# A change to a kernel

A Trainium2 kernel in Tile. Each change is traced through the code before it is run; then its result is given, and at the end why.

## The inputs

From the reference program:

~~~python
D_MODEL = 2048
BATCH = 1
SEQ = 512
DEPTH = 1
GRID_W = 64
MIX_WIDTH = D_MODEL
MLA_HEADS = 8
MLA_NOPE = 128
MLA_ROPE = 64
MLA_V = 128
MLA_Q_RANK = 512
MLA_KV_RANK = 256
ROPE_THETA = 10000.0
NA_HEADS = 8
NA_HEAD_DIM = 128
NA_ROWS_MAX = 8
NA_COLS = 16
D_FF = 4 * D_MODEL
Q_BLOCK = 128
NORM_EPS = 1e-6
MLA_WIDTH = MLA_HEADS * MLA_V
NA_WIDTH = NA_HEADS * NA_HEAD_DIM
MLA_QK = MLA_NOPE + MLA_ROPE
IN_COLS = MLA_Q_RANK + MLA_KV_RANK + MLA_ROPE + 3 * NA_WIDTH
kernel_name = "hybrid_mla_natten_sqrelu_block"
_drawn_inputs = setup_inputs
def setup_inputs(seed: int = 0) -> dict:
    key = jax.random.key(seed)
    ks = jax.random.split(key, 20)
    f32 = jnp.float32
    def nrm(k, shape, scale):
        return jax.random.normal(k, shape, f32) * scale
    def gain(k, n):
        return 1.0 + 0.02 * jax.random.normal(k, (DEPTH, n), f32)
    return {
        "x": jax.random.normal(ks[0], (BATCH, SEQ, D_MODEL), f32),
        "attn_norm_g": gain(ks[1], D_MODEL),
        "w_in": nrm(ks[2], (DEPTH, D_MODEL, IN_COLS), D_MODEL ** -0.5),
        "q_norm_g": gain(ks[3], MLA_Q_RANK),
        "w_uq": nrm(ks[4], (DEPTH, MLA_Q_RANK, MLA_HEADS * MLA_QK), MLA_Q_RANK ** -0.5),
        "kv_norm_g": gain(ks[5], MLA_KV_RANK),
        "w_ukv": nrm(ks[6], (DEPTH, MLA_KV_RANK, MLA_HEADS * (MLA_NOPE + MLA_V)), MLA_KV_RANK ** -0.5),
        "na_rpb": nrm(ks[7], (DEPTH, NA_HEADS, 2 * NA_ROWS_MAX - 1, 2 * NA_COLS - 1), 0.5),
        "mla_out_norm_g": gain(ks[8], MLA_WIDTH),
        "na_out_norm_g": gain(ks[9], NA_WIDTH),
        "w_out": nrm(ks[10], (DEPTH, MIX_WIDTH, D_MODEL), MIX_WIDTH ** -0.5),
        "mlp_norm_g": gain(ks[11], D_MODEL),
        "w_ff1": nrm(ks[12], (DEPTH, D_MODEL, D_FF), D_MODEL ** -0.5),
        "w_ff2": nrm(ks[13], (DEPTH, D_FF, D_MODEL), (1.5 * D_FF) ** -0.5),
        "final_norm_g": 1.0 + 0.02 * jax.random.normal(ks[14], (D_MODEL,), f32),
    }
def setup_inputs(seed=0):
    import zlib
    import numpy as np
    out = dict(_drawn_inputs(seed))
    spreads = {}
    factors = {'q_norm_g': 5.861,
     'kv_norm_g': 3.314,
     'mla_out_norm_g': 5.713,
     'na_out_norm_g': 5.424,
     'mlp_norm_g': 4.31,
     'final_norm_g': 2.8}
    for name, (base, spread) in spreads.items():
        noise = np.random.default_rng([zlib.crc32(name.encode()), seed]).standard_normal(out[name].shape)
        drawn = base * np.exp(spread * noise) if base else spread * noise
        out[name] = __import__('jax').numpy.asarray(drawn.astype(out[name].dtype))
    for name, factor in factors.items():
        out[name] = (out[name] * factor).astype(out[name].dtype)
    return out
~~~

## The kernel

This version passes the check below. Parts that the changes do not touch are left out, as marked.

~~~python
from contextlib import ExitStack
import numpy as np
import concourse.bass as bass
import concourse.tile as tile
from concourse import mybir
from concourse.masks import make_identity
from concourse._compat import with_exitstack
F32 = mybir.dt.float32
F32R = mybir.dt.float32r
AF = mybir.ActivationFunctionType
ALU = mybir.AluOpType
AX = mybir.AxisListType
PSUM = bass.MemoryType.PSUM
P = 128
D = 2048
S = 512
NM = S // P
DFF = 8192
QR, KVR, RP = 512, 256, 64
NCC = QR + KVR + RP
H = 8
QK = 192
EPS = 1e-6
MLA_SCALE = QK ** -0.5
NA_SCALE = 128 ** -0.5
UNIT = 1024
CH = [512] + [1024] * 7 + [512]
NSP = 3
G_MLP, G_Q, G_KV, G_A, G_N, G_IN, G_END = 0, 16, 20, 22, 30, 38, 54
@with_exitstack
def block_kernel(ctx, tc, x, xT, w_c, w_ckv, w_qkv, w_uqn, w_uqr, w_ukv, rpb, gcols, w_out, w_ff1, w_ff2, w_ff2s, g_fin,
                 cs, mask, out):
    nc = tc.nc
    KD = D // P
    stacks = {}
    def open_pool(name, bufs=1, **kw):
        e = ExitStack()
        p = e.enter_context(tc.tile_pool(name=name, bufs=bufs, **kw))
        stacks[name] = e
        return p
    def close_pool(name):
        stacks.pop(name).close()
    const = open_pool("const", side="left")
    wp = open_pool("wp", side="left")
    ps_mm = open_pool("ps_mm", space=PSUM)
    ps_ax = open_pool("ps_ax", space=PSUM)
    def mmt(name):
        return ps_mm.tile([P, 512], F32, name=name, tag="mm", bufs=4)
    def sct(name):
        return ps_ax.tile([P, 512], F32, name=name, tag="sc", bufs=2)
    def trt(name):
        return ps_ax.tile([P, 512], F32, name=name, tag="tr", bufs=1)
    def pvt(name):
        return ps_ax.tile([P, 512], F32, name=name, tag="pv", bufs=1)
    def raw_unit(src, name):
        n = src.shape[-1]
        raw = wp.tile([P, UNIT], F32, name=name + "r", tag="raw", bufs=3)
        nc.sync.dma_start(out=raw[:, :n], in_=src)
        return raw[:, :n]
    def unit_bufs(name):
        return [wp.tile([P, UNIT], F32R, name=f"{name}{t}", tag=t, bufs=4) for t in ("hi", "lo")]
    def unit(src, k, name):
        raw = raw_unit(src, name)
        n = src.shape[-1]
        u = [t[:, :n] for t in unit_bufs(name)]
        split(u[0], u[1], raw)
        return [t.rearrange("p (k n) -> p k n", k=k) for t in u]
    def split(hi, lo, src, scale=None):
        if scale is None:
            i = nc.scalar.copy(hi, src)
            nc.vector.tensor_tensor(out=lo, in0=src, in1=hi.bitcast(F32), op=ALU.subtract)
        else:
            i = nc.scalar.activation(hi, src, AF.Copy, scale=scale)
            nc.vector.scalar_tensor_tensor(out=lo, in0=src, scalar=scale, in1=hi.bitcast(F32),
                                           op0=ALU.mult, op1=ALU.subtract)
        return i
    def mm3(ps, a, b, first, last):
        (ah, al), (bh, bl) = a, b
        nc.tensor.matmul(ps, ah, bh, start=first, stop=False)
        nc.tensor.matmul(ps, ah, bl, start=False, stop=False)
        nc.tensor.matmul(ps, al, bh, start=False, stop=last)
    def scaled_copy(i, dst, src, scale):
        if i % 2 == 0:
            nc.scalar.activation(dst, src, AF.Copy, scale=scale)
        else:
            nc.vector.tensor_scalar(out=dst, in0=src, scalar1=scale, scalar2=None, op0=ALU.mult)
    def pair(u, k, cs_):
        return tuple(t[:, k, cs_] for t in u)
    ident = const.tile([P, P], F32, name="ident")
    make_identity(nc, ident)
    nhalf = const.tile([P, 4], F32, name="nhalf")
    nc.gpsimd.memset(nhalf, -0.5)
    ones = const.tile([P, P], F32, name="ones")
    nc.gpsimd.memset(ones, 1.0)
    gc = const.tile([P, G_END], F32, name="gc")
    nc.scalar.dma_start(out=gc, in_=gcols)
    css = const.tile([P, 2, NM, RP // 2], F32, name="css")
    stat = const.tile([P, 96], F32, name="stat")
    def rstd(dst, ss, n, cnt):
        nc.vector.tensor_scalar(out=dst, in0=ss, scalar1=1.0 / n, scalar2=EPS, op0=ALU.mult, op1=ALU.add)
        nc.gpsimd.tensor_tensor(out=dst, in0=dst, in1=nhalf[:, :cnt], op=ALU.pow)
    HR = RP // 2
    KH = KD // 2
    SQ_, RQ_, SX, RX, SP, SS_ = 8, 12, 40, 4, 64, 68
    hpool = open_pool("hpool", side="right")
    AT = [[hpool.tile([P, 3, 256], F32R, name=f"AT{k}_{j}") for j in range(2)] for k in range(KH)]
    AS = [[hpool.tile([P, 4, 256], F32R, name=f"AS{k}_{j}") for j in range(2)] for k in range(KH)]
    lat = open_pool("lat", side="right")
    cn = lat.tile([P, NM, QR], F32, name="cn")
    ckn = lat.tile([P, NM, KVR + RP], F32, name="ckn")
    krd = lat.tile([P, NM, 2, RP], F32, name="krd")
    jk = lat.tile([P, QR], F32, name="jk")
    ln = open_pool("ln", side="left")
    SO = (2, 3, 0, 1)
    def lnt(name, tag, w, bufs, dt=F32):
        return ln.tile([P, w], dt, name=name, tag=tag, bufs=bufs)
    def a21t(k):
        return [lnt(f"a21_{k}_{j}", f"a21{j}", 256, 2, F32R) for j in range(2)]
    rB = ln.tile([P, S], F32, name="rB")
    ab = ln.tile([P, S], F32, name="ab")
    a21_0 = a21t(0)
    xn0 = lnt("xn0", "xn", 1024, 1)
    def load_xT(k):
        t = ln.tile([P, 4, 256], F32, name=f"xt{k}", tag="xt", bufs=4)
        for j in range(2 if k == 0 else 1):
            w = 2 if k == 0 else 4
            nc.sync.dma_start(out=t[:, j * w:(j + 1) * w], in_=xT[k].rearrange("p (b n) -> p b n", b=4)[:, j * w:(j + 1) * w])
        return t
    xt0 = load_xT(0)
    x0 = xt0[:, :2].rearrange("p b n -> p (b n)")
    nc.vector.scalar_tensor_tensor(out=ab, in0=x0, scalar=-1.0, in1=x0, op0=ALU.mult, op1=ALU.max)
    rc = mmt("rc")
    for m in range(NM):
        nc.tensor.matmul(rc[:, m:m + 1], ab[:, SO[m] * P:(SO[m] + 1) * P], ones[:, :1], start=True, stop=True)
    sg, sc_ = stat[:, SS_:SS_ + NM], stat[:, SP:SP + NM]
    nc.vector.tensor_scalar(out=sg, in0=rc[:, :NM], scalar1=1.0 / P, scalar2=1e-3, op0=ALU.mult, op1=ALU.add)
    nc.vector.reciprocal(out=sc_, in_=sg)
    def spread(name, col, order, ab):
        ps = mmt(name)
        nc.vector.tensor_tensor(out=ab.rearrange("p (m n) -> p m n", m=NM), in0=ident.unsqueeze(1).broadcast_to([P, NM, P]),
                                in1=stat[:, col:col + NM].unsqueeze(2).broadcast_to([P, NM, P]), op=ALU.mult)
        for h in range(2):
            o = order[2 * h]
            nc.tensor.matmul(ps[:, h * 256:(h + 1) * 256], ones, ab[:, o * P:o * P + 256], start=True, stop=True)
        return ps
    rt_ = spread("rbt", SP, SO, ab)
    rB3 = rB.rearrange("p (b n) -> p b n", b=2)
    pcs = [mmt(f"pc{m}") for m in range(NM)]
    pks = [(sct, sct, trt, pvt)[m](f"pk{m}")[:, :KVR + RP] for m in range(NM)]
    def TT(out, a, b, op):
        nc.vector.tensor_tensor(out=out, in0=a, in1=b, op=op)
    def sums(k, xt):
        a21, a11, a22, a12 = (xt[:, b] for b in range(4))
        TT(a22, a21, a22, ALU.add)
        TT(a21, a11, a21, ALU.subtract)
        TT(a11, a22, a11, ALU.subtract)
        TT(a12, a12, a11, ALU.subtract)
        split(AS[k][0], AS[k][1], xt)
    pend = None
    for k in range(KH):
        xt = load_xT(k) if k else xt0
        for j in range(2):
            sc = nc.vector.scalar_tensor_tensor(out=xt[:, 2 * j:2 * j + 2], in0=xt[:, 2 * j:2 * j + 2],
                                                scalar=gc[:, G_IN + k + KH * j:G_IN + k + KH * j + 1],
                                                in1=rB3 if k else rt_.rearrange("p (b n) -> p b n", b=2), op0=ALU.mult, op1=ALU.mult)
        a21 = a21t(k) if k else a21_0
        if k == 0:
            with tc.issue_after(sc.ins):
                u = unit(w_c[k, 0], 2, f"wc{k}")
                u2 = unit(w_ckv[k, 0], 2, f"wk{k}")
            sa = split(AT[k][0], AT[k][1], xt[:, 1:4])
            split(a21[0], a21[1], xt[:, 0])
            with tc.issue_after(sa.ins):
                nc.scalar.copy(rB, rt_)
        else:
            with tc.issue_after(sa.ins):
                u = unit(w_c[k, 0], 2, f"wc{k}")
                u2 = unit(w_ckv[k, 0], 2, f"wk{k}")
            split(AT[k][0], AT[k][1], xt[:, 1:4])
            split(a21[0], a21[1], xt[:, 0])
# ... lines 181 to 183 left out
        for c in ((), (0,), (1,), (2,), (3,), (4,), (5,), (6, 7))[k]:
            xn = lnt(f"xn{c}", "xn", 1024, 1) if c else xn0
            nc.sync.dma_start(out=xn, in_=x[(c // 2) * P:(c // 2 + 1) * P, (c % 2) * 1024:(c % 2 + 1) * 1024])
            with tc.issue_after(sa.ins):
                nc.scalar.activation(xn, xn, AF.Square, accum_out=stat[:, SX + c:SX + c + 1])
        for j in range(2):
            for m in range(NM):
                ms = slice(m % 2 * P, (m % 2 + 1) * P)
                if j == 0 and m > 1:
                    a = tuple(t[:, ms] for t in a21)
                else:
                    a = tuple(t[:, (2 - m // 2 if j else 0), ms] for t in AT[k])
                st, sp_ = k == 0 and j == 0, k == KH - 1 and j == 1
                mm3(pcs[m], a, pair(u, j, slice(0, QR)), st, sp_)
                mm3(pks[m], a, pair(u2, j, slice(0, KVR + RP)), st, sp_)
    sums(*pend)
    nc.scalar.dma_start(out=css, in_=cs)
# ... lines 201 to 206 left out
        scaled_copy(m, cn[:, m], pcs[m], stat[:, RX + m:RX + m + 1])
    for m in range(NM):
        scaled_copy(m + 1, ckn[:, m], pks[m], stat[:, RX + m:RX + m + 1])
    close_pool("ln")
    rt_ = spread("rhot", RX, (0, 1, 2, 3), jk)
    n_d = tc.dram_tile([P * H, S], F32, name="n_d")
    a_d = tc.dram_tile([P * H, S], F32, name="a_d")
    g_d = tc.dram_tile([8, H, 47, 8], F32, name="g_d")
    b_d = tc.dram_tile([P, H, 256], F32, name="b_d")
    cq_d = tc.dram_tile([P, NM, QR], F32, name="cq_d")
    ckv_d = tc.dram_tile([P, NM, KVR], F32, name="ckv_d")
    kr_d = tc.dram_tile([P, NM, 2 * RP], F32, name="kr_d")
    q_d, k_d, v_d = ([tc.dram_tile([P, 1024], F32, name=f"{t}_d{p}") for p in range(4)] for t in "qkv")
    for qr in range(8):
        nc.gpsimd.dma_start(out=g_d[qr], in_=rpb[:, :, 7 - qr:15 - qr])
    for ql in range(16):
        nc.gpsimd.dma_start(out=b_d[ql * 8:(ql + 1) * 8],
                            in_=g_d[:, :, 15 - ql:47 - ql, :].rearrange("q h c r -> q h (c r)"))
    def opB(nm, src):
        u = unit_bufs(nm)
        split(u[0], u[1], src)
        return [t.rearrange("p (k n) -> p k n", k=8) for t in u]
    now, tasks = [0], []
    def hook():
        now[0] += 1
        while tasks and tasks[0][0] <= now[0]:
            tasks.pop(0)[2]()
    def at(due, fn):
        tasks.append((due, len(tasks), fn))
        tasks.sort(key=lambda t: t[:2])
    def strassen_t(nm, getA, b, m1, tile, v, t2):
        def prod(ps, a, bop, first):
            for kk in range(8):
                ah, al = getA(a, kk)
                bh, bl = (t[:, kk] for t in bop)
                kw = dict(skip_group_check=True)
                nc.tensor.matmul(ps, bh, ah, start=first and kk == 0, stop=False, **kw)
                nc.tensor.matmul(ps, bh, al, start=False, stop=False, **kw)
                nc.tensor.matmul(ps, bl, ah, start=False, stop=kk == 7, **kw)
            hook()
        b11, b21, b12, b22 = b
        PX, PY, PZ = mmt(f"px{nm}")[:, :256], mmt(f"py{nm}")[:, :256], mmt(f"pz{nm}")[:, :256]
        prod(PX, "a11", opB(f"ob11{nm}", b11), True)
        u2, z5 = tile("u2", 256), tile("z5", 256)
        nc.scalar.copy(m1, PX)
        prod(PY, "a12", opB(f"ob21{nm}", b21), True)
        TT(b11, b12, b11, ALU.subtract)
        TT(t2, b22, b11, ALU.subtract)
        prod(PX, "s2", opB(f"ot2{nm}", t2), False)
        TT(v[0][:, :256], PY, m1, ALU.add)
        nc.scalar.copy(u2, PX)
        prod(PZ, "s1", opB(f"ot1{nm}", b11), True)
        nc.scalar.copy(z5, PZ)
        TT(b12, b22, b12, ALU.subtract)
        prod(PX, "s3", opB(f"ot3{nm}", b12), False)
        TT(v[1][:, 256:], PX, z5, ALU.add)
        prod(PZ, "s4", opB(f"ob22{nm}", b22), False)
        TT(v[1][:, :256], PZ, u2, ALU.add)
        TT(t2, b21, t2, ALU.subtract)
        prod(PX, "a22", opB(f"ot4{nm}", t2), False)
        return PX
    nap = open_pool("nap", side="left")
    rho = nap.tile([P, S], F32, name="rho")
    nc.vector.tensor_copy(out=rho, in_=rt_)
    HA = {"a11": (0, AT), "a12": (2, AT), "a22": (1, AT), "s3": (0, AS), "s2": (1, AS), "s4": (3, AS), "s1": (2, AS)}
    def getH(a, kk):
        b, t = HA[a]
        return tuple(w[:, b] for w in t[kk])
    def latents(step):
        if step == 0:
            for m in range(NM):
                nc.scalar.activation(jk, cn[:, m], AF.Square, accum_out=stat[:, SQ_ + m:SQ_ + m + 1])
            rstd(stat[:, RQ_:RQ_ + NM], stat[:, SQ_:SQ_ + NM], QR, NM)
        if step == 1:
            for m in range(NM):
                nc.scalar.activation(jk[:, :KVR], ckn[:, m, :KVR], AF.Square, accum_out=stat[:, 16 + m:17 + m])
            rstd(stat[:, 20:24], stat[:, 16:20], KVR, NM)
        if step == 2:
            for m in range(NM):
                nc.scalar.activation(cn[:, m], cn[:, m], AF.Copy, scale=stat[:, RQ_ + m:RQ_ + m + 1])
            nc.sync.dma_start(out=cq_d, in_=cn)
        if step == 3:
            for m in range(NM):
                c = ckn[:, m, :KVR]
                nc.scalar.activation(c, c, AF.Copy, scale=stat[:, 20 + m:21 + m])
            nc.sync.dma_start(out=ckv_d, in_=ckn[:, :, :KVR])
        if step == 4:
            kt_ = jk.rearrange("p (j m r) -> p j m r", j=4, m=NM)
            x1, x2 = ckn[:, :, KVR:KVR + HR], ckn[:, :, KVR + HR:]
            for j, (a, f) in enumerate(((x1, css[:, 0]), (x2, css[:, 1]), (x1, css[:, 1]), (x2, css[:, 0]))):
                nc.vector.tensor_tensor(out=kt_[:, j], in0=a, in1=f, op=ALU.mult)
            nc.vector.tensor_tensor(out=krd[:, :, 0, :HR], in0=kt_[:, 0], in1=kt_[:, 1], op=ALU.subtract)
            nc.vector.tensor_tensor(out=krd[:, :, 0, HR:], in0=kt_[:, 2], in1=kt_[:, 3], op=ALU.add)
            nc.scalar.copy(krd[:, :, 1], krd[:, :, 0])
            nc.sync.dma_start(out=kr_d, in_=krd.rearrange("p m d r -> p m (d r)"))
    last = {}
    def na_proj(which, p):
        i = which * 4 + p
        nm = f"_{which}{p}"
        vt = nap.tile([P, 1024], F32, name=f"nv{nm}", tag="v", bufs=2)
        b = []
        for nh in range(2):
            for kh in range(2):
                src = w_qkv[kh, 2 * i + nh]
                if nh == 0:
                    b.append(raw_unit(src, f"nb{kh}{nm}"))
                else:
                    t = nap.tile([P, UNIT], F32, name=f"nb{kh}1{nm}", tag="b1", bufs=2)
                    nc.sync.dma_start(out=t, in_=src)
                    b.append(t)
        def tile(t, w):
            return nap.tile([P, w], F32, name=f"n{t}{nm}", tag=t, bufs=1)
        v = [vt[:, h * 512:(h + 1) * 512] for h in range(2)]
        PX = strassen_t(nm, getH, b, tile("m1", 256), tile, v, tile("t2", UNIT))
        if which < 2:
            nc.scalar.copy(v[0][:, 256:], PX)
            vv = vt.rearrange("p (h n) -> p h n", h=2)
            TT(vv, vv, rho.unsqueeze(1).broadcast_to([P, 2, S]), ALU.mult)
            if p == 3:
                last[which] = vt
            else:
                nc.scalar.dma_start(out=(q_d, k_d)[which][p], in_=vt)
            return
        nc.scalar.copy(v[0][:, 256:], PX)
        def rest():
            vn = nap.tile([P, NM, 256], F32, name=f"vn{p}", tag="v", bufs=2)
            for g in range(2):
                t = sct(f"vt{p}_{g}").rearrange("p (m h d) -> p m h d", m=2, h=2)
                for mm in range(2):
                    m = 2 * g + mm
                    for h in range(2):
                        nc.tensor.transpose(t[:, mm, h], v[h][:, m * P:(m + 1) * P], ident)
                for mm in range(2):
                    m = 2 * g + mm
                    nc.scalar.activation(vn[:, m].rearrange("p (h d) -> p h d", h=2), t[:, mm], AF.Copy,
                                         scale=stat[:, RX + m:RX + m + 1])
            nc.scalar.dma_start(out=v_d[p], in_=vn.rearrange("p m d -> p (m d)"))
        at(now[0] + 2, rest)
    for j in range(5):
        at(5 + 2 * j, lambda j=j: latents(j))
    for which in (2, 0, 1):
        na_proj(which, 0)
    close_pool("lat")
    na = open_pool("na", side="left")
    ssn = na.tile([P, S], F32, name="ssn")
    pbs = [na.tile([P, w], F32, name=f"pb{i}") for i, w in enumerate((256, 384, 384, 256))]
# ... lines 353 to 364 left out
    def na_load(h):
# ... lines 366 to 368 left out
        else:
            qT, kT = (na.tile([P, S], F32, name=f"n{t}{h}", tag=f"n{t}", bufs=1) for t in "qk")
            nc.sync.dma_start(out=qT, in_=q_d[p][:, h2 * S:(h2 + 1) * S])
            nc.sync.dma_start(out=kT, in_=k_d[p][:, h2 * S:(h2 + 1) * S])
        vn = na.tile([P, NM, P], F32, name=f"nvn{h}", tag="nv", bufs=1)
        nc.sync.dma_start(out=vn, in_=v_d[p].rearrange("p (m d) -> p m d", m=NM)[:, :, h2 * P:(h2 + 1) * P])
        bt = na.tile([P, 256], F32, name=f"bt{h}", tag="bt", bufs=1)
        nc.sync.dma_start(out=bt, in_=b_d[:, h, :])
        bm = na.tile([P, 3, 256], F32, name=f"bm{h}", tag="bm", bufs=1)
# ... lines 378 to 380 left out
    def na_steps(h, t0, gap):
        d = {}
        def start():
            d["in"] = na_load(h)
        at(t0 - 3, start)
        for i in range(4):
            t = t0 + int(i * gap)
            def s1(i=i):
                _, qT, kT, vn, bm = d["in"]
                nk, k0 = nks[i], k0s[i]
                sp = sct(f"ns{h}_{i}")
                nc.tensor.matmul(sp[:, :nk], qT[:, i * P:(i + 1) * P], kT[:, k0:k0 + nk], start=True, stop=True)
                pd = pbs[i][:, doff[i]:doff[i] + nk]
                nc.vector.scalar_tensor_tensor(out=pd, in0=sp[:, :nk], scalar=NA_SCALE,
                                               in1=bm[:, bvar[i], boff[i]:boff[i] + nk], op0=ALU.mult, op1=ALU.add)
                st = na.tile([P, 3], F32, name=f"nst{h}_{i}", tag="nst", bufs=4)
                nc.vector.tensor_reduce(out=st[:, 0:1], in_=pd, axis=AX.X, op=ALU.max, negate=True)
                nc.scalar.activation(pd, pd, AF.Exp, bias=st[:, 0:1], scale=1.0, accum_out=st[:, 1:2])
                nc.vector.reciprocal(out=st[:, 2:3], in_=st[:, 1:2])
                nc.vector.tensor_scalar(out=pd, in0=pd, scalar1=st[:, 2:3], scalar2=None, op0=ALU.mult)
            def s2(i=i):
                tp = trt(f"nt{h}_{i}")
                nb = nblk[i]
                for b in range(nb):
                    nc.tensor.transpose(tp[:, b * P:(b + 1) * P], pbs[i][:, b * P:(b + 1) * P], ident)
                d[i] = na.tile([P, 384], F32, name=f"npt{h}_{i}", tag="npt", bufs=2)
                nc.scalar.copy(d[i][:, :nb * P], tp[:, :nb * P])
            def s3(i=i):
                if i == 0:
                    d["po"] = pvt(f"no{h}")
                po, nb, vn = d["po"], nblk[i], d["in"][3]
                for b in range(nb):
                    nc.tensor.matmul(po[:, i * P:(i + 1) * P], vn[:, blk0[i] + b],
                                     d[i][:, b * P:(b + 1) * P], start=(b == 0), stop=(b == nb - 1))
                if i == 3:
                    finish_head(na, po, h, G_N, ssn, n_d, "n", 1)
            at(t, s1)
            at(t + 2, s2)
            at(t + 3, s3)
    def finish_head(pool, po, h, goff, ss, dst, tag, bufs=2):
        sq = pool.tile([P, S], F32, name=f"{tag}sq{h}", tag="fsq", bufs=1)
        og = pool.tile([P, S], F32, name=f"{tag}og{h}", tag="fog", bufs=bufs)
        nc.scalar.activation(og, po, AF.Copy, scale=gc[:, goff + h:goff + h + 1])
        if h == 0:
            nc.scalar.activation(ss, po, AF.Square)
        else:
            nc.scalar.activation(sq, po, AF.Square)
            nc.gpsimd.tensor_tensor(out=ss, in0=ss, in1=sq, op=ALU.add)
        nc.scalar.dma_start(out=dst[h * P:(h + 1) * P, :], in_=og)
    def token_rstd(ss, col, name):
        t = trt(name)
        for m in range(NM):
            nc.tensor.matmul(t[:, m:m + 1], ss[:, m * P:(m + 1) * P], ones[:, :1], start=True, stop=True)
        nc.vector.tensor_scalar(out=stat[:, col:col + NM], in0=t[:, :NM], scalar1=1.0 / (H * P), scalar2=EPS, op0=ALU.mult, op1=ALU.add)
        nc.gpsimd.tensor_tensor(out=stat[:, col:col + NM], in0=stat[:, col:col + NM], in1=nhalf[:, :NM], op=ALU.pow)
    RN, RA, R2, RF = 24, 28, 32, 36
    for p in range(4):
# ... lines 438 to 440 left out
        for h2 in range(2):
            na_steps(2 * p + h2, now[0] + (5 if p < 3 else 2) + 8 * h2, 2)
    close_pool("hpool")
    qsp = open_pool("qsp", side="right")
    qst = [qsp.tile([P, S], F32R, name=f"qst{h}") for h in range(H)]
    krh = qsp.tile([P, S], F32R, name="krh")
    krl = qsp.tile([RP, S], F32R, name="krl")
    cq = [qsp.tile([P, 4, S], F32R, name=f"cq{j}") for j in range(2)]
    ckv = [qsp.tile([P, 2, S], F32R, name=f"ckv{j}") for j in range(2)]
    ln = open_pool("ln", side="left")
    cnl = []
    for j in range(2):
        t = nap.tile([P, UNIT], F32, name=f"cnl{j}", tag="b1", bufs=2)
# ... lines 454 to 456 left out
    ckn = raw_unit(ckv_d.rearrange("p m n -> p (m n)"), "cknl").rearrange("p (m n) -> p m n", m=NM)
    hook()
    hook()
    for k in range(4):
        t = mmt(f"ct{k}")
        for m in range(NM):
            nc.tensor.transpose(t[:, m * P:(m + 1) * P], cn[m][:, k * P:(k + 1) * P], ident)
        split(cq[0][:, k], cq[1][:, k], t, gc[:, G_Q + k:G_Q + k + 1])
    hook()
    for k in range(2):
        t = mmt(f"kt{k}")
        for m in range(NM):
            nc.tensor.transpose(t[:, m * P:(m + 1) * P], ckn[:, m, k * P:(k + 1) * P], ident)
        split(ckv[0][:, k], ckv[1][:, k], t, gc[:, G_KV + k:G_KV + k + 1])
    hook()
    krs = raw_unit(kr_d.rearrange("p m n -> p (m n)"), "krs").rearrange("p (m n) -> p m n", m=NM)
    t = sct("krt")
# ... lines 474 to 479 left out
        raw = raw_unit(w_uqr[g, 0], f"wr{g}")
# ... lines 481 to 483 left out
    qrn = ln.tile([P, NM, H, 2, 2, HR], F32, name="qrn")
    for m in range(NM):
# ... lines 486 to 493 left out
        for d, (f0, f1, op) in enumerate(((cb, sb_, ALU.subtract), (sb_, cb, ALU.add))):
            o = qrn[:, m, :, 0, d]
            tmp = ln.tile([P, H, HR], F32, name=f"rt{m}_{d}", tag="rt", bufs=2)
# ... lines 497 to 500 left out
    def rope_T(h):
        t = sct(f"qt{h}")
        for m in range(NM):
            nc.tensor.transpose(t[:, m * P:(m + 1) * P], qrn[:, m, h].rearrange("p e d r -> p (e d r)"), ident)
        nc.scalar.copy(qst[h], t)
        lo = qst[h][RP:]
        nc.vector.tensor_tensor(out=lo, in0=t[RP:], in1=lo.bitcast(F32), op=ALU.subtract)
    RN, RA, R2, RF = 24, 28, 32, 36
    atq = open_pool("atq", side="right")
    def mla_weights(p):
        uq = unit(w_uqn[0, p], 4, f"wq{p}")
        return uq, unit(w_ukv[0, p], 2, f"wk{p}")
    def mla_qk(h, uq, u):
# ... lines 514 to 517 left out
        qq = [atq.tile([P, S], F32R, name=f"mqs{h}_{j}", tag=f"mq{j}", bufs=2) for j in range(2)]
# ... lines 519 to 522 left out
        kk = [atq.tile([P, S], F32R, name=f"mks{h}_{j}", tag=f"mk{j}", bufs=2) for j in range(2)]
        split(kk[0], kk[1], pk)
        return qq, kk
    def mla_v(p, u):
        v = [atq.tile([P, NM, 256], F32R, name=f"mv{p}_{j}", tag=f"mv{j}", bufs=2) for j in range(2)]
        for m in range(NM):
            pv_ = mmt(f"mvp{p}_{m}")
            for k in range(2):
                mm3(pv_[:, :256].rearrange("p (h c) -> p h c", h=2), tuple(c[:, k, m * P:(m + 1) * P] for c in ckv),
                    tuple(t[:, k].rearrange("p (h c) -> p h c", h=2)[:, :, 128:] for t in u), k == 0, k == 1)
            split(v[0][:, m], v[1][:, m], pv_[:, :256])
        return v
    def mla_attn(p, h2, q, k, v):
        h = 2 * p + h2
        po = pvt(f"mo{h}")
        for half in range(2):
            pT = [att.tile([P, NM, 256], F32R, name=f"mpt{h}_{half}_{j}", tag=f"mpt{j}", bufs=2) for j in range(2)]
            for qh in range(2):
# ... lines 541 to 546 left out
                st = att.tile([P, 4], F32, name=f"mst{h}_{i}", tag="mst", bufs=6)
                nc.vector.reduce_max(out=st[:, 0:1], in_=sp, axis=AX.X)
                nc.vector.tensor_scalar(out=st[:, 1:2], in0=st[:, 0:1], scalar1=-MLA_SCALE, scalar2=None, op0=ALU.mult)
                pb = att.tile([P, S], F32, name=f"mp{h}_{i}", tag="mp", bufs=3)
# ... lines 551 to 563 left out
    def mla_proj(h):
        p = h // 2
        if h % 2 == 0:
            wts[p] = mla_weights(p)
        qks[h] = mla_qk(h, *wts[p])
        if h % 2 == 0:
            vs[p] = mla_v(p, wts[p][1])
# ... lines 571 to 584 left out
    ssa = att.tile([P, S], F32, name="ssa")
# ... lines 586 to 590 left out
    def iot(name):
        return [iop.tile([P, UNIT], F32R, name=f"{name}_{j}", tag=f"io{j}", bufs=4) for j in range(2)]
    def load_T(src, i, name):
        t = [v.rearrange("p (k n) -> p k n", k=2) for v in iot(f"{name}{i}")]
        raw = wp.tile([P, UNIT], F32, name=f"{name}{i}r", tag="raw", bufs=3)
        rv = raw.rearrange("p (k n) -> p k n", k=2)
        nc.sync.dma_start(out=rv, in_=src.rearrange("(h p) n -> p h n", p=P)[:, 2 * i:2 * i + 2, :])
        split(t[0], t[1], rv)
        return t
    def out_half(aT, koff, n, evac, after=None, before=None):
        ps = [mmt(f"wo{koff}_{n}_{m}") for m in range(NM)]
        for g in range(4):
            u = unit(w_out[koff // 2 + g, n], 2, f"wo{koff}_{n}_{g}")
            for j in range(2):
                k = 2 * g + j
                for m in range(NM):
                    mm3(ps[m], tuple(t[:, j, m * P:(m + 1) * P] for t in aT[g]), pair(u, j, slice(0, 512)), k == 0, k == H - 1)
            if after is not None:
                after(g)
        if before is not None:
            before()
        for m in range(NM):
            evac(m, ps[m])
    aT = []
    xp0 = open_pool("xp0", side="left")
    X = [[xp0.tile([P, 512], F32, name=f"X0_{m}") for m in range(NM)]]
    nT = [load_T(n_d, i, "nT") for i in range(4)]
    def load_X(n):
        for m in range(NM):
            nc.sync.dma_start(out=X[n][m], in_=x[m * P:(m + 1) * P, n * 512:(n + 1) * 512])
    def swap_pools():
        token_rstd(ssa, RA, "ra")
        for name in ("att", "atq", "qsp"):
            close_pool(name)
        xpool = open_pool("xpool", side="left")
        X.extend([xpool.tile([P, 512], F32, name=f"X{n}_{m}") for m in range(NM)] for n in range(1, 4))
    for n in range(4):
        load_X(n)
        def ev(m, ps, n=n):
            xs = X[n][m]
            nc.vector.scalar_tensor_tensor(out=xs, in0=ps, scalar=stat[:, RN + m:RN + m + 1], in1=xs, op0=ALU.mult, op1=ALU.add)
        out_half(nT, 8, n, ev, (lambda g: aT.append(load_T(a_d, g, "aT"))) if n == 3 else None, swap_pools if n == 0 else None)
    ops1 = open_pool("ops1", side="right")
    hrp = open_pool("hrp", side="right")
    hr = hrp.tile([P, 8, S], F32, name="hr")
    hs_ = [hrp.tile([P, S], F32, name=f"hs{m}") for m in range(NM)]
    x_d = [tc.dram_tile([S, 512], F32, name=f"x_d{n}") for n in range(4)]
    ssx = const.tile([P, NM, 4], F32, name="ssx")
    ST = 48
    A = {k: [None, None] for k in ("a11", "a12", "a22", "s1", "s2", "s3", "s4")}
    def opt(pool, nm, g):
        if pool is iop:
            A[nm][g] = [v.rearrange("p (k n) -> p k n", k=4) for v in iot(f"{nm}_{g}")]
        else:
            A[nm][g] = [pool.tile([P, 4, 256], F32R, name=f"{nm}_{g}_{j}") for j in range(2)]
        return A[nm][g]
    def mix(n, t, pools, pool4):
        g = n % 2
        gks = [gc[:, G_MLP + 4 * n + j:G_MLP + 4 * n + j + 1] for j in range(4)]
        lo_, hi_ = hr[:, 4 * g:4 * g + 4, :256], hr[:, 4 * g:4 * g + 4, 256:]
        if n < 2:
            for j in range(4):
                nc.scalar.activation(hr[:, 4 * g + j], t[j], AF.Copy, scale=gks[j])
            o = opt(pools, "a11", g)
            split(o[0], o[1], lo_)
            TT(lo_, lo_, hi_, ALU.subtract)
            o = opt(pools, "s3", g)
            split(o[0], o[1], lo_)
            return None
        o = opt(pools, "a12", g)
        for j in range(4):
            split(o[0][:, j], o[1][:, j], t[j][:, :256], gks[j])
        for j in range(4):
            nc.vector.scalar_tensor_tensor(out=lo_[:, j], in0=t[j][:, 256:], scalar=gks[j], in1=lo_[:, j],
                                           op0=ALU.mult, op1=ALU.subtract)
        o = opt(pools, "s2", g)
        split(o[0], o[1], lo_)
        for j in range(4):
            nc.vector.scalar_tensor_tensor(out=hi_[:, j], in0=t[j][:, 256:], scalar=gks[j], in1=hi_[:, j],
                                           op0=ALU.mult, op1=ALU.add)
        o = opt(pools, "s1", g)
        split(o[0], o[1], hi_)
        for j in range(4):
            nc.vector.scalar_tensor_tensor(out=lo_[:, j], in0=t[j][:, :256], scalar=gks[j], in1=lo_[:, j],
                                           op0=ALU.mult, op1=ALU.subtract)
        o = opt(pool4, "s4", g)
        split(o[0], o[1], lo_)
        def rest(pool):
            o = opt(pool, "a22", g)
            for j in range(4):
                split(o[0][:, j], o[1][:, j], t[j][:, 256:], gks[j])
        return rest
    for n in range(4):
        def ev(m, ps, n=n):
            xs = X[n][m]
            nc.vector.scalar_tensor_tensor(out=xs, in0=ps, scalar=stat[:, RA + m:RA + m + 1], in1=xs, op0=ALU.mult, op1=ALU.add)
        out_half(aT, 0, n, ev)
        if n == 3:
            first = [iop.tile([P, UNIT], F32, name=f"b{kh}1_0", tag=f"io{kh}", bufs=4) for kh in range(2)]
            for kh in range(2):
                nc.sync.dma_start(out=first[kh], in_=w_ff1[kh, 1])
        hs = hs_
        for m in range(NM):
# ... lines 694 to 702 left out
        for j in range(4):
            b = (sct, trt, sct, pvt)[j](f"ht{n}_{j}")
            for m in range(NM):
                nc.tensor.transpose(b[:, m * P:(m + 1) * P], hs[m][:, j * P:(j + 1) * P], ident)
            t.append(b)
        if n == 3:
            close_pool("xpool")
            close_pool("xp0")
            rk = open_pool("rk", side="left")
        rest = mix(n, t, *((ops1, ops1) if n < 3 else (iop, rk)))
        if n == 2:
            rest(ops1)
        for m in range(NM):
            jk = hs[m]
            nc.scalar.activation(jk, hs[m], AF.Square, accum_out=ssx[:, m, n:n + 1])
    close_pool("hrp")
    vp = open_pool("vp", side="right")
    rest(vp)
    R2 = 32
    es = stat[:, ST + 8:ST + 8 + NM]
    nc.vector.reciprocal(out=es, in_=stat[:, ST:ST + NM])
    nc.vector.tensor_scalar(out=es, in0=es, scalar1=EPS, scalar2=None, op0=ALU.mult)
    nc.vector.reduce_sum(out=stat[:, R2:R2 + NM], in_=ssx, axis=AX.X)
    nc.vector.scalar_tensor_tensor(out=stat[:, R2:R2 + NM], in0=stat[:, R2:R2 + NM], scalar=1.0 / D, in1=es, op0=ALU.mult, op1=ALU.add)
    nc.vector.reciprocal(out=stat[:, R2:R2 + NM], in_=stat[:, R2:R2 + NM])
    NC_ = len(CH)
    home = [(c, q) for c in range(NC_) for q in range(CH[c] // 256)]
    f_d = [[tc.dram_tile([P, UNIT], F32, name=f"f_d{c}_{q}") for q in range(CH[c] // 256)] for c in range(NC_)]
    s_d = [[tc.dram_tile([P, UNIT], F32, name=f"s_d{c}_{q}") for q in range(CH[c] // 256)] for c in range(NC_)]
    def strassen(c):
        return 0 < c < NC_ - 1
    def blk(i, kh, nh):
        if nh == 0:
            return raw_unit(w_ff1[kh, 2 * i], f"b{kh}0_{i}")
        if i == 0:
            return first[kh]
        b = rk.tile([P, UNIT], F32, name=f"b{kh}1_{i}", tag=f"b{kh}1", bufs=2)
        nc.sync.dma_start(out=b, in_=w_ff1[kh, 2 * i + 1])
        return b
    def sb(pool, nm, i, w, bufs):
        return pool.tile([P, w], F32, name=f"{nm}_{i}", tag=nm, bufs=bufs)
    def getA(a, kk):
        return tuple(t[:, kk % 4] for t in A[a][kk // 4])
    def ff1_pair(i):
        b = [blk(i, kh, nh) for nh in range(2) for kh in range(2)]
        vt = sb(vp, "v", i, UNIT, 2)
        v = [vt[:, h * 512:(h + 1) * 512] for h in range(2)]
        t2 = sb(rk, "t2", i, UNIT, 1) if i else wp.tile([P, UNIT], F32, name="t2_0", tag="raw", bufs=3)
        PX = strassen_t(f"_{i}", getA, b, sb(rk, "m1", i, 256, 1), lambda t, w: sb(rk, t, i, w, 1), v, t2)
        nc.scalar.activation(v[0][:, 256:], PX, AF.Relu)
        for h in (1, 0):
            nc.scalar.activation(v[h], v[h], AF.Relu)
            nc.scalar.activation(v[h], v[h], AF.Square)
        c, q = home[i]
        nc.scalar.dma_start(out=f_d[c][q], in_=vt)
        if strassen(c):
            a11, a21, a12, a22 = (vt[:, j * 256:(j + 1) * 256] for j in range(4))
            st = sb(vp, "sv", i, UNIT, 2)
            s1, s2, s3, s4 = (st[:, j * 256:(j + 1) * 256] for j in range(4))
            TT(s1, a21, a22, ALU.add)
            TT(s3, a11, a21, ALU.subtract)
            TT(s2, s1, a11, ALU.subtract)
            TT(s4, a12, s2, ALU.subtract)
            nc.sync.dma_start(out=s_d[c][q], in_=st)
    for i in range(DFF // 256):
        ff1_pair(i)
    close_pool("rk")
    close_pool("vp")
    close_pool("ops1")
    fpool = open_pool("fpool", side="left")
    fsp = open_pool("fsp", side="left")
    sfp = open_pool("sfp", side="right")
    SF = [sfp.tile([P, 8, 2, 256], F32, name=f"SF{th}") for th in range(2)]
    def sf(m, n):
        return SF[m // 2][:, 2 * n:2 * n + 2, m % 2, :]
    F, SS = {}, {}
    def load_f(c, q):
        if q == 0:
            F[c] = []
        name = f"fa{c}_{q}"
        if c % 2 == 0:
            t = iot(name)
        else:
            t = [fpool.tile([P, UNIT], F32R, name=f"{name}_{j}", tag=f"f{j}", bufs=4) for j in range(2)]
        if c == 0:
            raw = raw_unit(f_d[c][q], name)
        else:
            raw = fsp.tile([P, UNIT], F32, name=name + "r", tag="fr", bufs=2)
            nc.sync.dma_start(out=raw, in_=f_d[c][q])
        split(t[0], t[1], raw)
        F[c].append([v.rearrange("p (b n) -> p b n", b=4) for v in t])
    def load_s(c, q):
        if q == 0:
            SS[c] = []
        raw = fsp.tile([P, UNIT], F32, name=f"sr{c}_{q}", tag="fr", bufs=2)
        nc.sync.dma_start(out=raw, in_=s_d[c][q])
        t = [fsp.tile([P, UNIT], F32R, name=f"fs{c}_{q}_{j}", tag=f"fs{q}{j}", bufs=1) for j in range(2)]
        split(t[0], t[1], raw)
        SS[c].append([v.rearrange("p (b n) -> p b n", b=4) for v in t])
    def fk(c, k, m):
        nk = CH[c] // 256
        b = 2 * (k // nk) + m // 2
        return tuple(x[:, b, m % 2 * P:(m % 2 + 1) * P] for x in F[c][k % nk])
    nf2 = [0]
    def f2t(name):
        i = nf2[0] % 8
        nf2[0] += 1
        return mmt(name) if i < 4 else (sct, sct, trt, pvt)[i - 4](name)
    def half(ap):
        return ap.rearrange("p (b n) -> p b n", b=2)
    def plain(c, n, k0, hook):
        ps = [f2t(f"f2_{c}_{n}_{m}") for m in range(NM)]
        ng = CH[c] // 256
        for g in range(ng):
            u = unit(w_ff2[k0 // 256 + g, n], 2, f"w2_{c}_{n}_{g}")
            hook()
            for j in range(2):
                k = 2 * g + j
                for m in range(NM):
                    mm3(ps[m], fk(c, k, m), pair(u, j, slice(0, 512)), k == 0, k == 2 * ng - 1)
        for m in range(NM):
            if c == 0:
                nc.scalar.copy(sf(m, n), half(ps[m]))
            else:
                TT(sf(m, n), half(ps[m]), sf(m, n), ALU.add)
    BLK = {"a11": 0, "a21": 1, "a12": 2, "a22": 3, "s1": 0, "s2": 1, "s3": 2, "s4": 3}
    def sprod(ps, c, a, b, first):
        kw = dict(skip_group_check=True)
        src = (F if a[0] == "a" else SS)[c]
        for mm in range(2):
            o = ps[:, mm, :]
            for kk in range(4):
                ah, al = (t[:, BLK[a], mm * P:(mm + 1) * P] for t in src[kk])
                bh, bl = (t[:, kk] for t in b)
                nc.tensor.matmul(o, ah, bh, start=first and kk == 0 and mm == 0, stop=False, **kw)
                nc.tensor.matmul(o, ah, bl, start=False, stop=False, **kw)
                nc.tensor.matmul(o, al, bh, start=False, stop=kk == 3, **kw)
    def sacc(ps, th, nb):
        TT(SF[th][:, nb], ps, SF[th][:, nb], ALU.add)
    def spair(c, j, hook):
        nm = f"{c}_{j}"
        kg = 2 * (c - 1)
        def ld(kh, nh):
            src = w_ff2s[kg + kh, 2 * j + nh]
            if nh == 0:
                return raw_unit(src, f"sb{kh}0_{nm}")
            b = fsp.tile([P, UNIT], F32, name=f"sb{kh}1_{nm}", tag=f"sb{kh}1", bufs=2)
            nc.sync.dma_start(out=b, in_=src)
            return b
        def opS(k, src):
            u = unit_bufs(f"{k}_{nm}")
            split(u[0], u[1], src)
            return [t.rearrange("p (k n) -> p k n", k=4) for t in u]
        b11, b21, b12, b22 = ld(0, 0), ld(1, 0), ld(0, 1), ld(1, 1)
        PX, PY, PZ = (half(f2t(f"s{x}{nm}")) for x in "xyz")
        t2 = fsp.tile([P, UNIT], F32, name=f"st2_{nm}", tag="st2", bufs=1)
        n1, n2 = 2 * j, 2 * j + 1
        sprod(PX, c, "a11", opS("sb11", b11), True)
        sacc(PX, 0, n1)
        sprod(PY, c, "a12", opS("sb21", b21), True)
        sacc(PY, 0, n1)
        TT(b11, b12, b11, ALU.subtract)
        TT(t2, b22, b11, ALU.subtract)
        hook()
        sprod(PX, c, "s2", opS("st2", t2), False)
        sacc(PX, 0, n2)
        sprod(PZ, c, "s1", opS("st1", b11), True)
        sacc(PZ, 1, n2)
        TT(b12, b22, b12, ALU.subtract)
        sprod(PX, c, "s3", opS("st3", b12), False)
        sacc(PX, 1, n2)
        hook()
        sprod(PZ, c, "s4", opS("sb22", b22), False)
        sacc(PZ, 0, n2)
        TT(t2, b21, t2, ALU.subtract)
        sprod(PX, c, "a22", opS("st4", t2), False)
        sacc(PX, 1, n1)
    def no_hook():
        pass
# ... lines 882 to 884 left out
    for c in range(NC_ - 1):
        nf = [(load_f, c + 1, q) for q in range(CH[c + 1] // 256)]
        ns_ = [(load_s, c + 1, q) for q in range(4)] if strassen(c + 1) else []
        def pop(lst):
            if lst:
                f, *a = lst.pop(0)
                f(*a)
# ... lines 892 to 895 left out
        def late():
            for _ in range(2):
                pop(todo)
        for n in range(NSP if strassen(c) else 0, 4):
            plain(c, n, k0, late)
        while todo:
# ... lines 902 to 905 left out
    gF = lpool.tile([P, D], F32, name="gF")
    nc.scalar.dma_start(out=gF, in_=g_fin.partition_broadcast(P))
    us = {}
    for n in range(4):
        for g in range(2):
            src = w_ff2[k0 // 256 + g, n]
            if n == 1:
                raw = raw_unit(src, f"wl{n}_{g}")
                u = iot(f"wl{n}_{g}")
                split(u[0], u[1], raw)
                us[n, g] = [t.rearrange("p (k n) -> p k n", k=2) for t in u]
                continue
            if n > 1:
                us[n, g] = unit(src, 2, f"wl{n}_{g}")
                continue
            raw = raw_unit(src, f"wl{n}_{g}")
            u = [lpool.tile([P, 2, 512], F32R, name=f"wl{n}_{g}_{j}") for j in range(2)]
            split(u[0].rearrange("p k n -> p (k n)"), u[1].rearrange("p k n -> p (k n)"), raw)
            us[n, g] = u
    RF = 36
    def load_x1(m):
        xs = [lpool.tile([P, 512], F32, name=f"xf{m}_{n}", tag="xf", bufs=16) for n in range(4)]
        for n in range(4):
            nc.sync.dma_start(out=xs[n], in_=x_d[n][m * P:(m + 1) * P, :])
        return xs
    def add_sf(m, xs):
        for n in range(4):
            nc.vector.scalar_tensor_tensor(out=half(xs[n]), in0=sf(m, n), scalar=stat[:, R2 + m:R2 + m + 1],
                                           in1=half(xs[n]), op0=ALU.mult, op1=ALU.add)
    xfs = [load_x1(m) for m in range(NM)]
    add_sf(0, xfs[0])
    for m in range(NM):
        jk = lpool.tile([P, S], F32, name=f"fj{m}", tag="fj", bufs=1)
# ... lines 939 to 979 left out
def kernel(**inputs):
# ... lines 981 to 983 left out
    def cols(g):
        return g.reshape(-1, P).T
# ... lines 986 to 991 left out
    def pack(w, k, n):
        kk, nn = w.shape
        return w.reshape(kk // (k * P), k, P, nn // n, n).transpose(0, 3, 2, 1, 4).reshape(kk // (k * P), nn // n, P, k * n)
# ... lines 995 to 1013 left out
    for name, v in feeds.items():
        v = np.ascontiguousarray(v)
        arrays[f"in_{name}_dram"] = v
        args.append(nc.dram_tensor(f"in_{name}_dram", v.shape, mybir.dt.from_np(v.dtype), kind="ExternalInput").ap())
    args.append(nc.dram_tensor("out_0_dram", (S, D), F32, kind="ExternalOutput").ap())
# ... lines 1019 to 1024 left out
~~~

## The check

Each version is built for the chip and then run in the instruction-level simulator with its race detector on. The run must end, and the outputs must be finite and agree with the reference within bounds. A version can fail by a data race, a semaphore race, a deadlock, NaN or inf, wrong values, a read of memory that it has not written, or a refusal by the build. The simulator fills memory that was never written with NaN and refuses most reads of bytes that still belong to an earlier tile. Tile gives a tile its slot at its first write; tiles of one tag take their slots in the order in which the code first writes them, while other ready work may be reordered; a deadlock over slots is found when the kernel is built.

## Change 1, to the kernel above

~~~diff
--- before.py
+++ after.py
@@ -234,37 +234,39 @@
     def at(due, fn):
         tasks.append((due, len(tasks), fn))
         tasks.sort(key=lambda t: t[:2])
-    def strassen_t(nm, getA, b, m1, tile, v, t2):
-        def prod(ps, a, bop, first):
-            for kk in range(8):
-                ah, al = getA(a, kk)
-                bh, bl = (t[:, kk] for t in bop)
-                kw = dict(skip_group_check=True)
-                nc.tensor.matmul(ps, bh, ah, start=first and kk == 0, stop=False, **kw)
-                nc.tensor.matmul(ps, bh, al, start=False, stop=False, **kw)
-                nc.tensor.matmul(ps, bl, ah, start=False, stop=kk == 7, **kw)
-            hook()
+    def prod(ps, getA, a, bop, first):
+        for kk in range(8):
+            ah, al = getA(a, kk)
+            bh, bl = (t[:, kk] for t in bop)
+            kw = dict(skip_group_check=True)
+            nc.tensor.matmul(ps, bh, ah, start=first and kk == 0, stop=False, **kw)
+            nc.tensor.matmul(ps, bh, al, start=False, stop=False, **kw)
+            nc.tensor.matmul(ps, bl, ah, start=False, stop=kk == 7, **kw)
+        hook()
+    def strassen_p1(nm, getA, b11):
+        PX = mmt(f"px{nm}")[:, :256]
+        prod(PX, getA, "a11", opB(f"ob11{nm}", b11), True)
+        return PX
+    def strassen_t(nm, getA, b, PX, tile, v, t2):
         b11, b21, b12, b22 = b
-        PX, PY, PZ = mmt(f"px{nm}")[:, :256], mmt(f"py{nm}")[:, :256], mmt(f"pz{nm}")[:, :256]
-        prod(PX, "a11", opB(f"ob11{nm}", b11), True)
-        u2, z5 = tile("u2", 256), tile("z5", 256)
+        PY, PZ = mmt(f"py{nm}")[:, :256], mmt(f"pz{nm}")[:, :256]
+        m1, u2, z5 = (tile(t, 256) for t in ("m1", "u2", "z5"))
         nc.scalar.copy(m1, PX)
-        prod(PY, "a12", opB(f"ob21{nm}", b21), True)
+        prod(PY, getA, "a12", opB(f"ob21{nm}", b21), True)
         TT(b11, b12, b11, ALU.subtract)
         TT(t2, b22, b11, ALU.subtract)
-        prod(PX, "s2", opB(f"ot2{nm}", t2), False)
+        prod(PX, getA, "s2", opB(f"ot2{nm}", t2), False)
         TT(v[0][:, :256], PY, m1, ALU.add)
         nc.scalar.copy(u2, PX)
-        prod(PZ, "s1", opB(f"ot1{nm}", b11), True)
+        prod(PZ, getA, "s1", opB(f"ot1{nm}", b11), True)
         nc.scalar.copy(z5, PZ)
         TT(b12, b22, b12, ALU.subtract)
-        prod(PX, "s3", opB(f"ot3{nm}", b12), False)
+        prod(PX, getA, "s3", opB(f"ot3{nm}", b12), False)
         TT(v[1][:, 256:], PX, z5, ALU.add)
-        prod(PZ, "s4", opB(f"ob22{nm}", b22), False)
+        prod(PZ, getA, "s4", opB(f"ob22{nm}", b22), False)
         TT(v[1][:, :256], PZ, u2, ALU.add)
         TT(t2, b21, t2, ALU.subtract)
-        prod(PX, "a22", opB(f"ot4{nm}", t2), False)
-        return PX
+        prod(PX, getA, "a22", opB(f"ot4{nm}", t2), False)
     nap = open_pool("nap", side="left")
     rho = nap.tile([P, S], F32, name="rho")
     nc.vector.tensor_copy(out=rho, in_=rt_)
@@ -317,7 +319,8 @@
         def tile(t, w):
             return nap.tile([P, w], F32, name=f"n{t}{nm}", tag=t, bufs=1)
         v = [vt[:, h * 512:(h + 1) * 512] for h in range(2)]
-        PX = strassen_t(nm, getH, b, tile("m1", 256), tile, v, tile("t2", UNIT))
+        PX = strassen_p1(nm, getH, b[0])
+        strassen_t(nm, getH, b, PX, tile, v, tile("t2", UNIT))
         if which < 2:
             nc.scalar.copy(v[0][:, 256:], PX)
             vv = vt.rearrange("p (h n) -> p h n", h=2)
@@ -743,12 +746,15 @@
         return pool.tile([P, w], F32, name=f"{nm}_{i}", tag=nm, bufs=bufs)
     def getA(a, kk):
         return tuple(t[:, kk % 4] for t in A[a][kk // 4])
-    def ff1_pair(i):
-        b = [blk(i, kh, nh) for nh in range(2) for kh in range(2)]
+    def ff1_p1(i):
+        b11 = blk(i, 0, 0)
+        return b11, strassen_p1(f"_{i}", getA, b11)
+    def ff1_pair(i, b11, PX):
+        b = [b11, blk(i, 1, 0), blk(i, 0, 1), blk(i, 1, 1)]
         vt = sb(vp, "v", i, UNIT, 2)
         v = [vt[:, h * 512:(h + 1) * 512] for h in range(2)]
         t2 = sb(rk, "t2", i, UNIT, 1) if i else wp.tile([P, UNIT], F32, name="t2_0", tag="raw", bufs=3)
-        PX = strassen_t(f"_{i}", getA, b, sb(rk, "m1", i, 256, 1), lambda t, w: sb(rk, t, i, w, 1), v, t2)
+        strassen_t(f"_{i}", getA, b, PX, lambda t, w: sb(rk, t, i, w, 1), v, t2)
         nc.scalar.activation(v[0][:, 256:], PX, AF.Relu)
         for h in (1, 0):
             nc.scalar.activation(v[h], v[h], AF.Relu)
@@ -764,8 +770,9 @@
             TT(s2, s1, a11, ALU.subtract)
             TT(s4, a12, s2, ALU.subtract)
             nc.sync.dma_start(out=s_d[c][q], in_=st)
+    p1 = [ff1_p1(i) for i in range(2)]
     for i in range(DFF // 256):
-        ff1_pair(i)
+        ff1_pair(i, *(p1[i] if i < 2 else ff1_p1(i)))
     close_pool("rk")
     close_pool("vp")
     close_pool("ops1")
~~~

### Trace

1. The diff in order.
 - `prod` leaves `strassen_t` and takes `getA` as an argument. Same matmuls, same `hook()`.
 - `strassen_p1` is new: it makes PX (tag `mm`, 4 banks) and runs the "a11" product from `opB` (tags `hi`/`lo`, 4 buffers each).
 - `strassen_t` now receives PX and makes PY, PZ and `m1`, `u2`, `z5` itself. It returns nothing.
 - `na_proj` calls both back to back.
 - `ff1_p1(i)` loads `b11` (tag `raw`, 3 buffers) and runs the first product.
 - `ff1_pair(i, b11, PX)` loads the other three blocks.
 - `p1 = [ff1_p1(i) for i in range(2)]` puts the first products of pairs 0 and 1 ahead of all the rest of pair 0.

2. `prod`. Is the accumulation altered? `start=first and kk == 0`, the operand order `bh, ah`, and `skip_group_check` are unchanged. Every call passes `getA`, then the name, the pair and the flag. With `first` True, PX starts; the later calls on PX pass False and add. The sums are those of before.

3. `na_proj`. `strassen_p1(nm, getH, b[0])` writes PX, calls `hook()`, then `strassen_t` writes `m1` from PX. Before, `m1` and `t2` were named before the hook, and PY and PZ too. A slot is given at the first write, and the first writes keep their order: PX matmul, hook tasks, `m1`, PY, `t2`, `u2`, PZ, `z5`. `tile("t2", UNIT)` is now called after the hook, which changes no write. PX is in scope for `nc.scalar.copy(v[0][:, 256:], PX)`. No difference arises here.

4. PSUM in ff1. Order of first writes in tag `mm`: px_0, px_1, py_0, pz_0. That is four banks for `bufs=4`. Next comes pair 1: py_1 and pz_1 take banks freed by pair 0 (px_0 is last read by the Relu activation that follows `strassen_t` in pair 0). Then px_2 comes after pair 1, as `ff1_p1(2)` is evaluated just before `ff1_pair(2, ...)`. px_1 stays live over pair 0, with three others: exactly full, so no shortage. Each tile has its own bank, so the `start` of py_0 clears no bits of px_1.

5. `hi`/`lo` in ff1. Writes go ob11_0, ob11_1, ob21_0, ot2_0, ot1_0 and so on, each read only by its own split and product. ot1_0 takes the slot of ob11_0, whose matmuls need nothing later. By themselves these tags move on.

6. Values for the early product of pair 1. Its "a11" operands A["a11"] were written in `mix` for n = 0 and 1, both before. `b11` of pair 1 is `raw_unit(w_ff1[kh, 2 * i], ...)`, loaded by its own DMA. The block is altered only inside its own pair, by `TT(b11, b12, b11, ALU.subtract)`, after the product's split in code. The value is right.

7. Tag `raw`, before the change, for pair 0: b00_0, b10_0 (the nh = 0 blocks) and `t2_0`, since `t2 = ... if i else wp.tile([P, UNIT], F32, name="t2_0", tag="raw", bufs=3)`. The nh = 1 blocks are `first[kh]` in `iop`. So three slots held three tiles, and b00_1 came fourth, after `t2_0` was written.

8. Tag `raw`, after the change. First writes in code order:
 - b00_0, DMA in `ff1_p1(0)`: slot 0.
 - b00_1, DMA in `ff1_p1(1)`: slot 1.
 - b10_0, DMA in `ff1_pair(0)`, `blk(i, 1, 0)`: slot 2.
 - t2_0, first written by `TT(t2, b22, b11, ALU.subtract)`: needs a fourth tile's slot.
 The physical numbers may be rotated by earlier `w_out` loads, but those tiles are finished with once split, so only the count matters. Which of the three can be released before that write?

9. Is b00_0 free? It is `b11` of pair 0. It is an input of the very instruction that must first write `t2_0`, and `opB("ot1_0", b11)` reads it once more afterwards. Its release depends on the write that needs its slot.

10. Is b10_0 free? It is `b21` of pair 0. Besides the split for ob21, it is read by `TT(t2, b21, t2, ALU.subtract)`, which reads `t2` as well. So its last reader depends on the first write of `t2_0`.

11. Is b00_1 free? It is `b11` of pair 1. Its early split is done, but `TT(b11, b12, b11, ALU.subtract)`, `TT(t2, b22, b11, ...)` and the split for `ot1_1` still touch it. Could the scheduler run these ahead? The two TTs might be ready, as `b12`, `b22` and `t2_1` live in `rk`. The split for `ot1_1` writes tags `hi`/`lo`, whose tiles are first written in code order, behind `ot2_0`. The split for `ot2_0` reads `t2_0`. So the release of b00_1 also waits on `t2_0`.

12. Other places: `ff1_pair(i, *(p1[i] if i < 2 else ff1_p1(i)))` uses the right tuples, and from i = 1 `t2` comes from `rk`, so the shortage belongs to pair 0 only. Lines left out of `out_half` and `mix` touch none of this; no unseen line frees a tile that a printed line still reads.

13. Weighing. The arithmetic, banks and refactored calls hold. The tag `raw` has three slots, and at the first write of `t2_0` all three hold tiles whose last readers stand behind that same write: b00_0 and b10_0 directly, b00_1 through the order of `hi`/`lo`. No reordering breaks this cycle, so it should be met at scheduling, when the kernel is built, before any value is computed. The forecast is a deadlock over slots.

Verdict before the run: it deadlocks (chance of passing: 3 in 100).

### Result

The version deadlocked.

~~~text
DeadlockException: Deadlock detected!
Tile t2_0_7430 (needed by I-7466, InstTensorTensor from kernel.py::151) is waiting for a slot of tag 'raw' of pool 'wp' (bufs=3); all of that tag's slots are held by b00_0r_7365, b00_1r_7396, b10_0r_7427.
Tile b01_3_8084 (needed by I-8085, InstDMACopy from kernel.py::743) is waiting for a slot of tag 'b01' of pool 'rk' (bufs=2); all of that tag's slots are held by b01_1_7622, b01_2_7850.
Tile b11_3_8086 (needed by I-8087, InstDMACopy from kernel.py::743) is waiting for a slot of tag 'b11' of pool 'rk' (bufs=2); all of that tag's slots are held by b11_1_7624, b11_2_7852.
If the tiles on a line above must be live at the same time, raise bufs= for their tag or give some of them another tag.
  line 1026, in kernel: with tile.TileContext(nc) as tc:
~~~

## Trying a fix

Steps 8 to 11 found it: `t2_0` waits for tag `raw` (bufs=3), held by `b00_0`, `b00_1`, `b10_0`. The `b01_3` and `b11_3` waits (bufs=2) follow, pairs 1 and 2 being stalled. Either `t2_0` or `b00_1` must leave `raw`; `rk` already has a `t2` slot.

~~~diff
--- before.py
+++ after.py
@@ -754,5 +754,5 @@
         vt = sb(vp, "v", i, UNIT, 2)
         v = [vt[:, h * 512:(h + 1) * 512] for h in range(2)]
-        t2 = sb(rk, "t2", i, UNIT, 1) if i else wp.tile([P, UNIT], F32, name="t2_0", tag="raw", bufs=3)
+        t2 = sb(rk, "t2", i, UNIT, 1)
         strassen_t(f"_{i}", getA, b, PX, lambda t, w: sb(rk, t, i, w, 1), v, t2)
         nc.scalar.activation(v[0][:, 256:], PX, AF.Relu)
~~~

`t2_0` now takes the `t2` slot that `rk` reserves for later pairs, so no bytes are added. `t2_1` waits only for the `ot4_0` split. In `raw`, `b10_1` can follow `b00_0` once `ot1_0` is split, while the early product stays. Risks are the order in which tags first appear in `rk`, whose bytes earlier X tiles used, and a fault in the rotation of four `mm` banks. Both look sound, so a pass is likely. Chance of passing: 90 in 100.

The patched version passed the check.

The run confirms that the build no longer deadlocks, and the diff leaves the early product of pair 1 in place; the patched version was not run on a chip. The patch cures the fault. It gives up the separate places of `t2_0` and `t2_1`, which now share one slot in turn. "Either `t2_0` or `b00_1` must leave `raw`" is too strong: the message itself also offers to "raise bufs= for their tag".

## Why change 1 failed

When all slots of a tag are held, a new tile can take one only if some holder's last reader does not stand behind the write that needs the slot. The rule comes from giving slots at first write, in code order within a tag. Before the change, pair 0 used `raw` only for its two nh = 0 blocks and `t2_0`, so three buffers were enough, and the load for pair 1 came after that write.

On a chip. The build stops while the instructions are being ordered, so no program exists and nothing reaches a chip.

The trace in hindsight. The forecast was right. Steps 8 to 11 decided it, and they hold.

Step 12 speaks of lines left out of `out_half` and `mix`, but both functions are printed whole; the omitted lines stand elsewhere. The finding does not rest on them.

The first run supports step 11, since b00_1 is listed as a holder, although the message does not print the `hi`/`lo` order that keeps it there. The trace did not foresee the waits of b01_3 and b11_3. The patched version passed with the `mm` tiles as the change orders them, which bears out step 4.

To carry over. When a change moves a later iteration's load ahead of the current one, list the tiles of that load's tag in order of first write, including any one-off tile borrowed from the tag such as `t2_0`. For each holder, check whether any of its readers or writers stands behind the write that needs the slot; the cycle closes only if this is so for every holder.
